# Two-layer encoder: latent attention, long convolution and gated feed-forward

A Trainium2 kernel in Tile, and a series of changes to it. Each change is traced through the code, then its result is given.

Most fp32 matmul operands are split into a float32r `hi` (copied on ScalarE) and a remainder `lo` (subtracted on VectorE or GpSimd), and `mm3` adds three matmuls into one PSUM tile. Projection weights stream from DRAM through three `raw` slots into `hip` and `lop` slots; most activations live in one-tag `heap` slots of 128 by 272 fp32. An opening loop computes the first three projections of layer 0 in four 512-column steps, after which `drive` interleaves generators for attention pairs, convolution groups and tables with the main projection stream. The feed-forward then runs in chunks: `gate_up` of one chunk is written before `down` of the previous one. Tile derives the semaphores and slot waits from the tile accesses, and `chain` adds only scheduling-order edges.

## The inputs

The reference program's inputs, by name, type and shape:

~~~text
x: float32 [1, 256, 2048]
meta_tokens: float32 [16, 2048]
norm_mix_g: float32 [2, 2048]
w_in: float32 [2, 2048, 3904]
q_lat_g: float32 [2, 512]
kv_lat_g: float32 [2, 256]
w_uq: float32 [2, 512, 1536]
w_ukv: float32 [2, 256, 2048]
q_norm_g: float32 [2, 192]
k_norm_g: float32 [2, 192]
conv_w: float32 [2, 3, 3072]
conv_b: float32 [2, 3072]
filt_w1: float32 [2, 33, 64]
filt_b1: float32 [2, 64]
filt_freq1: float32 [2, 64]
filt_w2: float32 [2, 64, 64]
filt_b2: float32 [2, 64]
filt_freq2: float32 [2, 64]
filt_w3: float32 [2, 64, 2048]
hy_skip: float32 [2, 1024]
attn_out_g: float32 [2, 1024]
hy_out_g: float32 [2, 1024]
w_out: float32 [2, 2048, 2048]
norm_ffn_g: float32 [2, 2048]
w_gate: float32 [2, 2048, 5632]
w_up: float32 [2, 2048, 5632]
w_down: float32 [2, 5632, 2048]
~~~

## The kernel

This version passes the check below. Parts that the changes do not touch are left out, as marked.

~~~python
import math
from contextlib import ExitStack
import concourse.bass as bass
import concourse.tile as tile
from concourse import mybir
from concourse.masks import make_identity
from concourse._compat import with_exitstack
F32 = mybir.dt.float32
F32R = mybir.dt.float32r
AF = mybir.ActivationFunctionType
ALU = mybir.AluOpType
AX = mybir.AxisListType
P = 128
T = 272
NM = 16
KT = 16
NL = 2
DFF_T = 44
FF_CHUNKS = ((0, 11), (11, 11), (22, 11), (33, 11))
HEADS = 8
EPS = 1e-6
SCALE = 192.0 ** -0.5
C_GM, C_GF, C_GQL, C_GKL = 0, 16, 32, 36
C_QN, C_QR, C_QRS, C_KN, C_KR, C_KRS = 38, 39, 40, 41, 42, 43
C_W0, C_W1, C_W2, C_CB = 44, 68, 92, 116
C_AG, C_HG = 140, 148
C_B1, C_F1, C_B2, C_F2 = 156, 157, 158, 159
C_T0 = 160
NP = 161
TS = 306
NR = 18
RAW_BUFS = 3
SPLIT_W = 1024
SPLIT_BUFS = 5
HEAP = 107
GB = 3
CHAINS = ("dma", "hi", "lo")
PREP = 2
NEARLY = 2
QV = 3
SCHED = (
    dict(lat=1, nets=0, pair=(4, 4, 11, 11), tab=16, conv=(14, 15, 17, 18), gq=1, gp=2, gt=3, gl=1, gw=2, gm=1, gf=3, gk=2, gu=3, gy=2, uw=(1,), fe=1),
    dict(lat=0, nets=0, pair=(2, 6, 9, 11), tab=14, conv=(12, 17, 17, 22), gq=2, gp=2, gt=1, gl=1, gw=2, gm=1, gf=1, gk=2, gu=2, gy=2, uw=(), fe=1),
)
@with_exitstack
def tile_hybrid_encoder(ctx: ExitStack, tc: tile.TileContext, a: dict):
    nc = tc.nc
    PS = bass.MemoryType.PSUM
    cpool = ctx.enter_context(tc.tile_pool(name="cpool", bufs=1))
    heap = ctx.enter_context(tc.tile_pool(name="heap", bufs=HEAP))
    rawp = ctx.enter_context(tc.tile_pool(name="rawp", bufs=RAW_BUFS))
    hip = ctx.enter_context(tc.tile_pool(name="hip", bufs=SPLIT_BUFS))
    lop = ctx.enter_context(tc.tile_pool(name="lop", bufs=SPLIT_BUFS))
    smallp = ctx.enter_context(tc.tile_pool(name="smallp", bufs=24))
    remp = ctx.enter_context(tc.tile_pool(name="remp", bufs=4))
    psg = ctx.enter_context(tc.tile_pool(name="psg", bufs=GB, space=PS))
    psa = ctx.enter_context(tc.tile_pool(name="psa", bufs=8 - GB, space=PS))
    MM = nc.tensor.matmul
    TR = nc.tensor.transpose
    chains = {}
    def chain(key, bi):
        if key in CHAINS:
            if key in chains:
                tc.add_manual_dep(
                    bi.ins, chains[key],
                    mybir.DependencyInfo(mybir.DependencyClass.NoSync, mybir.DependencyReason.DATA),
                    reason="stream order")
            chains[key] = bi.ins.name
        return bi
    uid = [0]
    def nm(s):
        uid[0] += 1
        return f"{s}_{uid[0]}"
    def HT(name, dt=F32):
        return heap.tile([P, T], dt, tag="t1", name=nm(name))
    def SM(name):
        return smallp.tile([P, 1], F32, tag="s1", name=nm(name))
    def PG(name):
        return psg.tile([P, 512], F32, tag="g", name=nm(name))
    def PA(name):
        return psa.tile([P, 512], F32, tag="a", name=nm(name))
    ident = cpool.tile([P, P], F32, name="ident")
    make_identity(nc, ident)
    ones = cpool.tile([P, P], F32, name="ones")
    nc.gpsimd.memset(ones, 1.0)
    epsb = cpool.tile([P, 1], F32, name="epsb")
    nc.gpsimd.memset(epsb, EPS)
    par = cpool.tile([P, NL * NP], F32, name="par")
    nc.scalar.dma_start(out=par, in_=a["par"])
    cosT = cpool.tile([P, T], F32, name="cosT")
    sinT = cpool.tile([P, T], F32, name="sinT")
    def pc(l, c):
        return par[:, l * NP + c : l * NP + c + 1]
    hq = [cpool.tile([P, 4, T], F32, name=f"h{q}") for q in range(4)]
    h = [hq[m // 4][:, m % 4, :] for m in range(KT)]
    def split(hi, lo, src, g=None, chained=False, pool=False):
        if g is None:
            h_ = nc.scalar.copy(out=hi, in_=src)
            l_ = (nc.gpsimd if pool else nc.vector).tensor_tensor(
                out=lo, in0=src, in1=hi.bitcast(F32), op=ALU.subtract)
            if chained:
                chain("hi", h_)
                if not pool:
                    chain("lo", l_)
        else:
            nc.scalar.activation(hi, src, AF.Copy, scale=g)
            nc.vector.scalar_tensor_tensor(
                out=lo, in0=src, scalar=g, in1=hi.bitcast(F32), op0=ALU.mult, op1=ALU.subtract
            )
    def load(src, rows, width, name):
        t = HT(name)
        nc.sync.dma_start(out=t[:rows, :width], in_=src)
        return t
    def load_raw(src, ncols, name):
        raw = rawp.tile([P, 2048], F32, tag="raw", name=nm(name))
        chain("dma", nc.sync.dma_start(out=raw[:, :ncols], in_=src))
        return raw
    class Parts:
        def __init__(self, src, ncols, name, pool=()):
            self.tiles, self.name = [], name
            if src is None:
                return
            raw = load_raw(src, ncols, name)
            for c in range(0, ncols, SPLIT_W):
                self.more(raw, c, min(SPLIT_W, ncols - c), c // SPLIT_W in pool)
        def more(self, raw, c, w, pool=False):
            o = c % SPLIT_W
            if o == 0:
                hi = hip.tile([P, SPLIT_W], F32R, tag="hi", name=nm(self.name + "h"))
                lo = lop.tile([P, SPLIT_W], F32R, tag="lo", name=nm(self.name + "l"))
                self.tiles.append((hi, lo))
            hi, lo = self.tiles[-1]
            split(hi[:, o : o + w], lo[:, o : o + w], raw[:, c : c + w], chained=True, pool=pool)
        def at(self, c, n=P):
            hi, lo = self.tiles[c // SPLIT_W]
            o = c % SPLIT_W
            return hi[:, o : o + n], lo[:, o : o + n]
    def mm3(ps, lh, ll, rh, rl, first, last):
        MM(ps, lhsT=lh, rhs=rh, start=first, stop=False)
        MM(ps, lhsT=lh, rhs=rl, start=False, stop=False)
        MM(ps, lhsT=ll, rhs=rh, start=False, stop=last)
    def gemm_tile(ps, src, nk, xs, t0, name, pool=()):
        parts = Parts(src, nk * P, name, pool)
        for k in range(nk):
            wh, wl = parts.at(k * P)
            xh, xl = xs[k]
            mm3(ps[:, : T - t0], wh, wl, xh[:, t0:T], xl[:, t0:T], k == 0, k == nk - 1)
    def rstd(acc, n, t0, name, more=None):
        w = slice(t0, T)
        ps = PA(name + "s")
        MM(ps[:, : T - t0], lhsT=ones, rhs=acc[:, w], start=True, stop=more is None)
        if more is not None:
            MM(ps[:, : T - t0], lhsT=ones, rhs=more[:, w], start=False, stop=True)
        t = HT(name + "r")
        rsqrt(t, HT(name + "r0"), HT(name + "m"), ps[:, : T - t0], w, n)
        return t
    def rsqrt(t, r0, m, psw, w, n):
        nc.scalar.activation(t[:, w], psw, AF.Ln, bias=epsb[:, 0:1], scale=1.0 / n)
        nc.scalar.activation(r0[:, w], t[:, w], AF.Exp, scale=-0.5)
        nc.vector.tensor_scalar(out=m[:, w], in0=psw, scalar1=1.0 / n, scalar2=EPS,
                                op0=ALU.mult, op1=ALU.add)
        nc.scalar.activation(t[:, w], r0[:, w], AF.Square)
        nc.vector.scalar_tensor_tensor(out=t[:, w], in0=t[:, w], scalar=-0.5, in1=m[:, w],
                                       op0=ALU.mult, op1=ALU.mult)
        nc.vector.scalar_tensor_tensor(out=t[:, w], in0=t[:, w], scalar=1.5, in1=r0[:, w],
                                       op0=ALU.add, op1=ALU.mult)
    class Sum2:
        def __init__(self, name):
            self.acc = self.more = None
            self.name = name
        def add(self, src, t0=0, eng=None, pool_sq=False):
            w = slice(t0, T)
            sq = HT(self.name + "q")
            if pool_sq:
                nc.gpsimd.tensor_tensor(out=sq[:, w], in0=src, in1=src, op=ALU.mult)
            else:
                nc.scalar.activation(sq[:, w], src, AF.Square)
            if self.acc is None:
                self.acc = sq
            else:
                (eng or nc.gpsimd).tensor_tensor(out=self.acc[:, w], in0=self.acc[:, w], in1=sq[:, w], op=ALU.add)
    class Normed:
        def __init__(self, l, gcol, t0, name):
            self.l, self.gcol, self.t0, self.name = l, gcol, t0, name
            self.x = []
            self.sum = Sum2(name)
        def split(self, m):
            w = slice(self.t0, T)
            hi, lo = HT(self.name + "h", F32R), HT(self.name + "l", F32R)
            split(hi[:, w], lo[:, w], h[m][:, w], pc(self.l, self.gcol + m))
            self.x.append((hi, lo))
        def square(self, m):
            self.sum.add(h[m][:, self.t0 : T], self.t0)
        def add(self, m):
            self.split(m)
            self.square(m)
        def rstd(self):
            return rstd(self.sum.acc, 2048, self.t0, self.name, self.sum.more)
    TWO_PI = 2.0 * math.pi
    TP_HI = 6.28125
    TP_LO = TWO_PI - TP_HI
    MAGIC = 1.5 * 2.0 ** 23
    last_fn = [None]
    def ln_exp_tables():
        with tc.issue_after(last_fn[0].ins):
            nc.scalar.preload_act_table_set("natural_log_exp_and_others")
    fw = cpool.tile([64, NL * P], F32, name="fw")
    zT = cpool.tile([64, T], F32, name="zT")
    st = [[cpool.tile([P, TS], F32R, name=f"st{i}_{l}") for i in range(2)] for l in range(NL)]
    def sine(ps, l, cb, cf):
        x, k = HT("sx"), HT("sk")
        x, k = x[:64], k[:64]
        nc.vector.tensor_scalar(out=x, in0=ps, scalar1=pc(l, cb)[:64], scalar2=pc(l, cf)[:64],
                                op0=ALU.add, op1=ALU.mult)
        nc.vector.tensor_scalar(out=k, in0=x, scalar1=1.0 / TWO_PI, scalar2=MAGIC,
                                op0=ALU.mult, op1=ALU.add)
        nc.vector.tensor_scalar(out=k, in0=k, scalar1=MAGIC, scalar2=None, op0=ALU.subtract)
        nc.vector.scalar_tensor_tensor(out=x, in0=k, scalar=-TP_HI, in1=x, op0=ALU.mult, op1=ALU.add)
        nc.vector.scalar_tensor_tensor(out=x, in0=k, scalar=-TP_LO, in1=x, op0=ALU.mult, op1=ALU.add)
        nc.vector.tensor_scalar(out=x, in0=x, scalar1=3.1415925, scalar2=-3.1415925,
                                op0=ALU.min, op1=ALU.max)
        last_fn[0] = nc.scalar.activation(k, x, AF.Sin)
        return k
    def filter_nets():
        h1, h2 = [], []
        for l in range(NL):
            ps = PA("f1")
            MM(ps[:64, :T], lhsT=fw[:33, l * P : l * P + 64], rhs=zT[:33], start=True, stop=True)
            h1.append(sine(ps[:64, :T], l, C_B1, C_F1))
        yield
        for l in range(NL):
            ps = PA("f2")
            MM(ps[:64, :T], lhsT=fw[:64, l * P + 64 : (l + 1) * P], rhs=h1[l], start=True, stop=True)
            h2.append(sine(ps[:64, :T], l, C_B2, C_F2))
        ln_exp_tables()
        yield
        for l in range(NL):
            st1, st2 = st[l]
            nc.gpsimd.memset(st1.bitcast(F32), 0.0)
            nc.gpsimd.memset(st2.bitcast(F32), 0.0)
            for d, e, n in ((0, 0, 265), (265, 256, 9), (288, 265, 7), (297, 265, 7)):
                src, o = h2[l][:, e : e + n], slice(d, d + n)
                nc.scalar.copy(out=st1[:64, o], in_=src)
                nc.scalar.copy(out=st2[:64, o], in_=src)
                nc.vector.tensor_tensor(out=st1[64:, o], in0=src, in1=st1[:64, o].bitcast(F32), op=ALU.subtract)
        yield
    nx = Normed(0, C_GM, 0, "nm")
    pre = [PG("pre") for _ in range(3)]
    raws = [rawp.tile([P, 2048], F32, tag="raw", name=nm("first")) for _ in range(3)]
    for q in range(4):
        for m in ((0, 2), (2, 4)) if q == 0 else ((0, 4),):
            nc.sync.dma_start(out=hq[q][:, m[0] : m[1], :], in_=a["xT"][:, 4 * q + m[0] : 4 * q + m[1], :])
            if m[0] == 0:
                for b in range(3):
                    nc.sync.dma_start(out=raws[b][:, 512 * q : 512 * (q + 1)],
                                      in_=a["w_in"][0, b][:, 512 * q : 512 * (q + 1)])
    nc.scalar.preload_act_table_set("natural_log_exp_and_others")
    parts = [Parts(None, 0, "pre") for _ in range(3)]
    odd = Sum2("nm")
    for q in range(4):
        for m in range(4 * q, 4 * q + 4):
            nx.split(m)
        for b in range(3):
            parts[b].more(raws[b], 512 * q, 512, b == PREP)
        for m in range(4 * q, 4 * q + 4):
            if m % 2:
                odd.add(h[m], 0, nc.gpsimd, True)
            else:
                nx.sum.add(h[m], 0, nc.vector)
        for k in range(4 * q, 4 * q + 4):
            for b in range(3):
                wh, wl = parts[b].at(k * P)
                mm3(pre[b][:, :T], wh, wl, nx.x[k][0], nx.x[k][1], k == 0, k == KT - 1)
    nx.sum.more = odd.acc
    nc.scalar.dma_start(out=fw, in_=a["fw"])
    nc.scalar.dma_start(out=zT[:33], in_=a["zT"])
    nc.scalar.dma_start(out=cosT, in_=a["cosT"])
    nc.scalar.dma_start(out=sinT, in_=a["sinT"])
    CH = ((0, 128), (128, 240), (240, 272))
    def drive(fill, threads):
        live, todo = [], sorted(threads, key=lambda x: x[0])
        i = 0
        done = False
        while not done or live or todo:
            if not done:
                done = next(fill, "end") == "end"
            while todo and (todo[0][0] <= i or done):
                live.append(todo.pop(0)[1])
            live = [t for t in live if next(t, "end") != "end"]
            i += 1
    for l in range(NL):
        last = l == NL - 1
        sched = SCHED[l]
        def gap(key):
            for _ in range(sched[key]):
                yield
        q0 = NM if last else 0
        w = slice(q0, T)
        NT = T - q0
        qch = ((16, 144), (144, 272)) if last else ((16, 144), (144, 272), (0, 16))
        r1 = nx.rstd()
        xs = nx.x
        def w_in(b, t0, name):
            if l == 0 and b < 3:
                return pre[b]
            ps = (PA if l == 0 and b < 7 else PG)(name)
            gemm_tile(ps, a["w_in"][l, b], KT, xs, t0, name, sched["uw"] if name == "u" else ())
            return ps
        def latent(b0, n, t0, name, raws=None, s=None, pss=None):
            w = slice(t0, T)
            raws = [] if raws is None else raws
            s = s or Sum2(name)
            for i in range(n):
                ps = pss[i] if pss else w_in(b0 + i, t0, name)
                c = HT(name + "c")
                nc.vector.tensor_tensor(out=c[:, w], in0=ps[:, : T - t0], in1=r1[:, w], op=ALU.mult)
                s.add(c[:, w], t0)
                raws.append(c)
            return raws, s
        def latent_norm(raws, s, t0, gcol, width, name):
            w = slice(t0, T)
            r = rstd(s.acc, width, t0, name)
            out = []
            for i, c in enumerate(raws):
                nc.vector.scalar_tensor_tensor(out=c[:, w], in0=c[:, w], scalar=pc(l, gcol + i),
                                               in1=r[:, w], op0=ALU.mult, op1=ALU.mult)
                hi, lo = HT(name + "h", F32R), HT(name + "l", F32R)
                split(hi[:, w], lo[:, w], c[:, w])
                out.append((hi, lo))
            return out
        SW = ((0, 32), (32, 0), (64, 96), (96, 64))
        def rope_tables(cg, cgs):
            cg_, sg_ = HT("cg"), HT("sg")
            nc.gpsimd.tensor_scalar(out=cg_, in0=cosT, scalar1=pc(l, cg), scalar2=None, op0=ALU.mult)
            nc.gpsimd.tensor_scalar(out=sg_, in0=sinT, scalar1=pc(l, cgs), scalar2=None, op0=ALU.mult)
            return cg_, sg_
        def rope(src, tabs, t0):
            w = slice(t0, T)
            xsw, o = HT("rs"), HT("ro")
            for d, s in SW:
                nc.scalar.copy(out=xsw[d : d + 32, w], in_=src[s : s + 32])
            nc.vector.tensor_tensor(out=o[:, w], in0=src, in1=tabs[0][:, w], op=ALU.mult)
            nc.gpsimd.tensor_tensor(out=xsw[:, w], in0=xsw[:, w], in1=tabs[1][:, w], op=ALU.mult)
            nc.gpsimd.tensor_tensor(out=o[:, w], in0=o[:, w], in1=xsw[:, w], op=ALU.add)
            return o
# ... lines 346 to 382 left out
        def latents():
            at["qla"] = latent_norm(qlc, qls, q0, C_GQL, 512, "ql")
            ktab = rope_tables(C_KR, C_KRS)
            at["qtab"] = rope_tables(C_QR, C_QRS)
            krot = rope(kr, ktab, 0)
            khi, klo = HT("krh", F32R), HT("krl", F32R)
            split(khi, klo, krot)
            at["krot"] = (khi, klo)
            at["krsq"] = HT("krsq")
            nc.scalar.activation(at["krsq"], kr, AF.Square)
            yield
        def softmax(ps, n, rk, rq, name):
            mx, sm = SM("mx"), SM("sm")
            p = HT(name)
            nc.vector.tensor_tensor(out=p[:n], in0=ps[:n, :T], in1=rk[:n], op=ALU.mult)
            nc.vector.tensor_reduce(out=mx[:n], in_=p[:n], axis=AX.X, op=ALU.max)
            nc.vector.tensor_scalar(out=mx[:n], in0=mx[:n], scalar1=rq[1][:n], scalar2=None, op0=ALU.mult)
            nc.scalar.activation(p[:n], p[:n], AF.Exp, bias=mx[:n], scale=rq[0][:n], accum_out=sm[:n])
            nc.vector.reciprocal(out=sm[:n], in_=sm[:n])
            nc.vector.tensor_scalar(out=p[:n], in0=p[:n], scalar1=sm[:n], scalar2=None, op0=ALU.mult)
            return p
        def pair(pr):
            parts = Parts(a["w_qk"][l, pr], 2048, "wq")
            pst = []
# ... lines 407 to 414 left out
            def head_evict(ps, gcol, sqr, half, t0, name):
                w = slice(t0, T)
                hi, lo, sq = HT(name + "h", F32R), HT(name + "l", F32R), HT(name + "s")
                nc.scalar.activation(sq[:, w], ps, AF.Square)
                split(hi[:, w], lo[:, w], ps, pc(l, gcol))
                hs = slice(64 * half, 64 * half + 64)
                nc.gpsimd.tensor_tensor(out=sq[hs, w], in0=sq[hs, w], in1=sqr[hs, w], op=ALU.add)
                return hi, lo, sq
# ... lines 423 to 434 left out
            for j in range(2):
# ... lines 436 to 439 left out
                ke.append(head_evict(ps[:, :T], C_KN, at["krsq"], j, 0, "kn"))
            yield from gap("gq")
            nq = len(qch)
            rk = [rstd(ke[j][2], 192, 0, "kn") for j in range(2)]
            ps = PA("qn")
            for j in range(2):
                for c, (s0, s1) in enumerate(qch):
                    o = j * nq + c
                    s1 = max(s1, s0 + P)
                    MM(ps[:, o : o + 1], lhsT=qe[j][2][:, s0:s1], rhs=ones[:, :1], start=True, stop=True)
            rq, rqn = HT("rq"), HT("rqn")
            rsqrt(rq, HT("rqt"), HT("rqm"), ps[:, : 2 * nq], slice(0, 2 * nq), 192)
            nc.vector.tensor_scalar(out=rqn[:, : 2 * nq], in0=rq[:, : 2 * nq], scalar1=-SCALE, scalar2=None, op0=ALU.mult)
            nc.vector.tensor_scalar(out=rq[:, : 2 * nq], in0=rq[:, : 2 * nq], scalar1=SCALE, scalar2=None, op0=ALU.mult)
            yield from gap("gp")
            def scores(j):
                ps_ = []
                kh, kl = ke[j][:2]
                qh, ql = qe[j][:2]
                for c, (s0, s1) in enumerate(qch):
# ... lines 460 to 462 left out
                    pw = ps[:n, :T]
                    MM(pw, lhsT=qr[j][:, s0:s1], rhs=at["krot"][0], start=True, stop=False)
                    MM(pw, lhsT=qr[j][:, s0:s1], rhs=at["krot"][1], start=False, stop=False)
                    mm3(pw, qh[:, s0:s1], ql[:, s0:s1], kh, kl, False, True)
                    ps_.append(softmax(ps, n, rk[j], (rq[:, o : o + 1], rqn[:, o : o + 1]), "p"))
                return ps_
# ... lines 469 to 485 left out
            def outp(j, pt):
# ... lines 487 to 489 left out
                for c, (c0, c1) in enumerate(CH[:2]):
                    n = c1 - c0
                    mm3(po[:, :NT], vs[c][pr][0][:n, o], vs[c][pr][1][:n, o], pt[c][0][:n, w], pt[c][1][:n, w],
                        c == 0, False)
                MM(po[:, :NT], lhsT=vs[2][pr][0][:96, o], rhs=pt[2][0][:96, w], start=False, stop=True)
                hi, lo = HT("mh", F32R), HT("ml", F32R)
                sum_a.add(po[:, :NT], q0)
                split(hi[:, w], lo[:, w], po[:, :NT], pc(l, C_AG + hd))
                amix[hd] = (hi, lo)
            p0 = scores(0)
# ... lines 500 to 510 left out
        def stream_tile(j, b, t0):
            ps = w_in(b, t0, "u")
            w = slice(t0, T)
            u, c = HT("u"), HT("uc")
            nc.vector.tensor_tensor(out=u[:, w], in0=ps[:, : T - t0], in1=r1[:, w], op=ALU.mult)
            nc.scalar.activation(c[:, w], u[:, w], AF.Identity, scale=pc(l, C_W1 + j), bias=pc(l, C_CB + j))
            nc.vector.scalar_tensor_tensor(out=c[:, t0 + 1 : T], in0=u[:, t0 : T - 1], scalar=pc(l, C_W0 + j),
                                           in1=c[:, t0 + 1 : T], op0=ALU.mult, op1=ALU.add)
            nc.vector.scalar_tensor_tensor(out=c[:, t0 : T - 1], in0=u[:, t0 + 1 : T], scalar=pc(l, C_W2 + j),
                                           in1=c[:, t0 : T - 1], op0=ALU.mult, op1=ALU.add)
            return c
        def hyena_in():
            for i in range(8):
                x1 = stream_tile(8 + i, 7 + 2 * i, 0)
                yield
                v = stream_tile(16 + i, 8 + 2 * i, 0)
                nc.gpsimd.tensor_tensor(out=v, in0=v, in1=x1, op=ALU.mult)
                vvs[i] = v
                yield
            for i in range(8):
                x0s[i] = stream_tile(i, 23 + i, q0 - 2 if q0 else 0)
                yield
# ... lines 533 to 535 left out
        def conv_tables():
            W = (256, 256, 256, 128)
            def loads(src, rows, widths, name):
                out, c = [], 0
                for wd in widths:
                    out.append((load(src[:rows, c : c + wd], rows, wd, name), wd))
                    c += wd
                return out
            def table(raws, name):
                out = []
                for raw, wd in raws:
                    hi, lo = HT(name + "h", F32R), HT(name + "l", F32R)
                    split(hi[:, :wd], lo[:, :wd], raw[:, :wd])
                    out.append((hi, lo))
                return out
            def rem_table(raws):
                out = []
                for raw, wd in raws:
                    t = HT("fr", F32R)
                    nc.scalar.copy(out=t[:96, :wd], in_=raw[:96, :wd])
                    nc.vector.tensor_tensor(out=t[64:96, :wd], in0=raw[64:96, :wd],
                                            in1=t[64:96, :wd].bitcast(F32), op=ALU.subtract)
                    out.append(t)
                return out
            r0 = loads(a["dft"], P, (256,) * 5, "ftw")
            yield from gap("gt")
            r1_ = loads(a["rdft"], 96, W, "frw")
            ft["main"] = table(r0, "ft")
            yield from gap("gt")
            r0 = loads(a["idft"], P, (T,) * 5, "itw")
            ft["rem"] = rem_table(r1_)
            yield from gap("gt")
            ft["inv"] = table(r0, "it")
            yield
        FT = {"R0": (((0, 0, 0),), (0, 0)), "R1": (((0, P, 1),), (0, P)),
# ... lines 571 to 573 left out
              "PB": (((4, 0, 0), (4, P, 1)), (3, 0))}
        def dft(ps, name, sig, first=True, last_=True):
            main, rem = sig
            blocks, (ri, ro) = FT[name]
            for x, (i, o, c) in enumerate(blocks):
                th, tl = ft["main"][i]
                sh, sl = main[c]
                mm3(ps, th[:, o : o + P], tl[:, o : o + P], sh[:, :256], sl[:, :256],
                    first and x == 0, False)
            MM(ps, lhsT=ft["rem"][ri][:96, ro : ro + P], rhs=rem[:96, :256], start=False, stop=last_)
        def rem_tile(name):
            t = HT(name, F32R)
            nc.gpsimd.memset(t.bitcast(F32)[:96, :256], 0.0)
            return t
        def rem_split(t, src, cs):
            nc.scalar.copy(out=t[0:NR, cs], in_=src)
            nc.scalar.copy(out=t[64 : 64 + NR, cs], in_=src)
            nc.vector.tensor_tensor(out=t[32 : 32 + NR, cs], in0=src, in1=t[0:NR, cs].bitcast(F32), op=ALU.subtract)
        def conv_group(g):
# ... lines 593 to 597 left out
            skip = load(a["skip"][l, g], NR, 256, "skip")
            yield from gap("gl")
            def parts_of(t, name):
                hi, lo = HT(name + "h", F32R), HT(name + "l", F32R)
                split(hi[:, :256], lo[:, :256], t[:, :256])
                return hi, lo
            w3 = []
            for op, x, y in ((ALU.add, wf, wb), (ALU.subtract, wb, wf)):
                t = HT("w3s")
                nc.gpsimd.tensor_tensor(out=t[:, :256], in0=x[:, :256], in1=y[:, :256], op=op)
                w3.append(t)
            yield from gap("gw")
            w3 = [parts_of(t, "w3") for t in w3]
            yield from gap("gm")
            def filt(c0, n):
                ps = PA("h")
                for x, (hi, lo) in enumerate(w3):
                    o = ps[:n, x * 256 : (x + 1) * 256]
                    MM(o, lhsT=st1[:, c0 : c0 + n], rhs=hi[:, :256], start=True, stop=False)
                    MM(o, lhsT=st2[:, c0 : c0 + n], rhs=lo[:, :256], start=False, stop=True)
                return ps
            fs = ([], [])
# ... lines 620 to 641 left out
            for lst, (d, r) in zip((am, bm), fs):
                for op in (ALU.add, ALU.subtract):
                    t = HT("av")
                    (nc.gpsimd if op == ALU.add else (nc.gpsimd if sched["fe"] else nc.vector)).tensor_tensor(out=t[:, :256], in0=d[:, :256], in1=r[:, :256], op=op)
                    lst.append(t)
            yield from gap("gf")
            am, bm = ([parts_of(t, "k") for t in x] for x in (am, bm))
            arem, brem = rem_tile("ar"), rem_tile("br")
# ... lines 650 to 652 left out
            for i in range(2):
                vv = vvs[2 * g + i]
                f, r = HT("vf"), remp.tile([P, NR], F32, tag="r1", name=nm("vr"))
# ... lines 656 to 661 left out
                folded.append((f, r))
            yield from gap("gk")
            A, B = (am, arem), (bm, brem)
            ker = {}
            for names in (("R0", "I0"), ("R1", "I1"), ("P",)):
                ps = PA("K" + names[0])
                for x, name in enumerate(names):
                    o = ps[:, x * 256 : (x + 1) * 256]
                    if name == "P":
                        dft(o, "PA", A, True, False)
                        dft(o, "PB", B, False, True)
                    else:
                        dft(o, name, B if x else A)
# ... lines 675 to 694 left out
            U = (um, urem)
            yield from gap("gu")
            ys = []
            def ysplit(y):
                hi, lo = HT("yh", F32R), HT("yl", F32R)
                split(hi[:, :256], lo[:, :256], y[:, :256])
                ys.append((hi, lo))
            for j in range(2):
# ... lines 703 to 718 left out
            ysplit(t)
            yield from gap("gy")
            for i in range(2):
                m = 2 * g + i
# ... lines 723 to 730 left out
                hi, lo = HT("mh", F32R), HT("ml", F32R)
                split(hi[:, w], lo[:, w], y[:, w], pc(l, C_HG + m))
                ymix[m] = (hi, lo)
            yield
        def add_res(m, ps, r):
            psw = ps[:, :NT]
            nc.vector.tensor_tensor(out=psw, in0=psw, in1=r[:, w], op=ALU.mult)
            nc.vector.tensor_tensor(out=h[m][:, w], in0=h[m][:, w], in1=psw, op=ALU.add)
        def fill():
            yield from hyena_in()
            r_a = rstd(sum_a.acc, 1024, q0, "ra")
            for m in range(KT):
                ps = PG("wo")
                gemm_tile(ps, a["w_out"][l, 0, m], 8, amix, q0, "wo")
                add_res(m, ps, r_a)
                yield
        threads = [(sched["lat"], latents())] + [(t0, pair(p)) for p, t0 in enumerate(sched["pair"])]
        if not last:
            threads.append((sched["nets"], filter_nets()))
        threads.append((sched["tab"], conv_tables()))
        threads += [(t0, conv_group(g)) for g, t0 in enumerate(sched["conv"])]
        drive(fill(), threads)
        r_y = rstd(sum_y.acc, 1024, q0, "ry")
# ... lines 754 to 762 left out
        def gate_up(c):
            f0, fn = FF_CHUNKS[c]
            for f in range(f0, f0 + fn):
                pg = PG("fg")
                gemm_tile(pg, a["w_gate"][l, f], KT, xf, q0, "wg")
                pu = PG("fu")
                gemm_tile(pu, a["w_up"][l, f], KT, xf, q0, "wu")
                t, u = HT("gt"), HT("up")
                nc.vector.tensor_tensor(out=t[:, w], in0=pg[:, :NT], in1=r2[:, w], op=ALU.mult)
                last_fn[0] = nc.scalar.activation(t[:, w], t[:, w], AF.Silu)
                nc.vector.tensor_tensor(out=u[:, w], in0=pu[:, :NT], in1=r2[:, w], op=ALU.mult)
                nc.gpsimd.tensor_tensor(out=t[:, w], in0=t[:, w], in1=u[:, w], op=ALU.mult)
                hi, lo = HT("ah", F32R), HT("al", F32R)
                split(hi[:, w], lo[:, w], t[:, w])
                acts[f] = (hi, lo)
        nx = None if last else Normed(l + 1, C_GM, 0, "nm")
        def down(c, final):
            f0, fn = FF_CHUNKS[c]
            for m in range(KT):
                ps = PG("fd")
                gemm_tile(ps, a["w_down"][l, m][:, f0 * P : (f0 + fn) * P], fn,
                          [acts[f] for f in range(f0, f0 + fn)], q0, "wd")
                nc.vector.tensor_tensor(out=h[m][:, w], in0=h[m][:, w], in1=ps[:, :NT], op=ALU.add)
                if final:
                    if last:
                        nc.sync.dma_start(out=a["out"][m], in_=h[m][:, w])
                    else:
                        nx.add(m)
        nch = len(FF_CHUNKS)
        gate_up(0)
        for c in range(1, nch):
            gate_up(c)
            down(c - 1, False)
        if not last:
            ln_exp_tables()
        down(nch - 1, True)
def host_layout(inp):
    import numpy as np
# ... lines 801 to 805 left out
    def blocks(w, nk):
        k, m = w.shape
        return np.ascontiguousarray(
            w.reshape(nk, P, m // P, P).transpose(2, 1, 0, 3).reshape(m // P, P, nk * P))
    hy = 832
    cols = [np.arange(512, 640), np.arange(640, 768), np.tile(np.arange(768, 832), 2)]
# ... lines 812 to 843 left out
    for l in range(NL):
        q = par[:, l]
        def put(c, v):
            v = v.reshape(-1, P).T
            q[:, c : c + v.shape[1]] = v
        def dup(v):
            return np.tile(v, 2)
# ... lines 851 to 886 left out
    o["cosT"] = np.ascontiguousarray(np.tile(np.cos(ang).T, (2, 1))).astype(f)
    o["sinT"] = np.ascontiguousarray(np.tile((np.sin(ang) * sgn).T, (2, 1))).astype(f)
# ... lines 889 to 908 left out
    C, S = np.cos(an), np.sin(an)
# ... lines 910 to 913 left out
    def blocks_of(rows):
# ... lines 915 to 918 left out
        for lay in ("RIIR", "RR  ", "  II"):
            pair = []
            for d in range(2):
                b = np.zeros((len(rows), P))
                for x, kind in enumerate(lay):
                    if kind == "R":
                        b[:, 32 * x : 32 * x + 17] = c * (even if d == 0 else ~even)
                    elif kind == "I":
                        b[:, 32 * x : 32 * x + 17] = s_ * (~even if d == 0 else even)
                pair.append(b)
            top.append(pair)
        return top
    m = blocks_of(up)
# ... lines 932 to 943 left out
    WC = (C * cf / n).T
    WS = (S * cf / n).T
# ... lines 946 to 953 left out
def kernel(**inputs):
    import numpy as _np
    import concourse.bacc as _bacc
    import concourse.tile as _tile
    from concourse import mybir as _mybir
    from concourse.bass_utils import run_bass_kernel_spmd as _run
# ... lines 960 to 962 left out
    for name, arr in arrays.items():
        aps[name] = nc.dram_tensor(name, arr.shape, _mybir.dt.from_np(arr.dtype), kind="ExternalInput").ap()
    aps["out"] = nc.dram_tensor("out", (KT, P, 256), _mybir.dt.float32, kind="ExternalOutput").ap()
    with _tile.TileContext(nc, schedule_with_timeline_sim=True) as tc:
        tile_hybrid_encoder(tc, aps)
    r = _run(nc, [arrays], core_ids=[0])
# ... lines 969 to 971 left out
~~~

## The check

Each version is built for the chip and then run in the instruction-level simulator with its race detector on. The run must end, and the outputs must be finite and agree with the reference within bounds. A version can fail by a data race (a PSUM bank conflict among them), a semaphore race, a deadlock, NaN or inf, wrong values, a read of memory that it has not written, or a refusal by the build. The simulator fills memory that was never written with NaN and refuses most reads of bytes that still belong to an earlier tile. Tile gives a tile its slot at its first write; tiles of one tag take their slots in the order in which the code first writes them, while other ready work may be reordered; a deadlock over slots is found when the kernel is built.

## Change 1, to the kernel above

~~~diff
--- before.py
+++ after.py
@@ -16,7 +16,7 @@
 KT = 16
 NL = 2
 DFF_T = 44
-FF_CHUNKS = ((0, 11), (11, 11), (22, 11), (33, 11))
+FF_CHUNKS = ((0, 16), (16, 16), (32, 12))
 HEADS = 8
 EPS = 1e-6
 SCALE = 192.0 ** -0.5
@@ -30,9 +30,9 @@
 TS = 306
 NR = 18
 RAW_BUFS = 3
-SPLIT_W = 1024
-SPLIT_BUFS = 5
-HEAP = 107
+SPLIT_W = 512
+SPLIT_BUFS = 6
+HEAP = 112
 GB = 3
 CHAINS = ("dma", "hi", "lo")
 PREP = 2
@@ -124,13 +124,10 @@
             for c in range(0, ncols, SPLIT_W):
                 self.more(raw, c, min(SPLIT_W, ncols - c), c // SPLIT_W in pool)
         def more(self, raw, c, w, pool=False):
-            o = c % SPLIT_W
-            if o == 0:
-                hi = hip.tile([P, SPLIT_W], F32R, tag="hi", name=nm(self.name + "h"))
-                lo = lop.tile([P, SPLIT_W], F32R, tag="lo", name=nm(self.name + "l"))
-                self.tiles.append((hi, lo))
-            hi, lo = self.tiles[-1]
-            split(hi[:, o : o + w], lo[:, o : o + w], raw[:, c : c + w], chained=True, pool=pool)
+            hi = hip.tile([P, SPLIT_W], F32R, tag="hi", name=nm(self.name + "h"))
+            lo = lop.tile([P, SPLIT_W], F32R, tag="lo", name=nm(self.name + "l"))
+            split(hi[:, :w], lo[:, :w], raw[:, c : c + w], chained=True, pool=pool)
+            self.tiles.append((hi, lo))
         def at(self, c, n=P):
             hi, lo = self.tiles[c // SPLIT_W]
             o = c % SPLIT_W
~~~

The change cuts weight splits into 512-column tiles, makes `more` allocate a new `hi`/`lo` pair on every call, sets `SPLIT_BUFS` to 6 and `HEAP` to 112, and regroups `FF_CHUNKS` as 16, 16 and 12. Two things are to be checked: whether every `at` lookup lands on columns that a `more` call wrote, and whether 112 `heap` slots hold `xf`, two chunks of `acts` and the temporaries.

Each `more` call appends one pair and writes `hi[:, :w]` and `lo[:, :w]`. `at` takes entry `c // SPLIT_W` at offset `c % SPLIT_W`. The constructor steps `c` by 512, so piece i is entry i. `gemm_tile` asks for `nk * P` columns with `nk` 16, 12 or 8: four, three or two full pieces. The opening loop calls `more` at `512 * q` with width 512 before it reads `k` from 4q to 4q + 3, and for those `k * P // 512` is q. `pair` splits 2048 columns, again four full pieces. Each printed lookup meets written columns.

`xf` is 16 pairs, 32 slots, and `r2` is one. `gate_up(1)` is written before `down(0)`, so two chunks of 16 pairs, 64 slots, are live together, and `t` and `u` bring the count to 99 of 112. `gate_up(2)` follows `down(0)`, which reads chunk 0 and, with `final` false, makes no `HT` call, so those slots come free. The other phases make the same `HT` calls as the kernel above, which runs with 107 slots.

The five added slots cost 5440 bytes per partition, while `hip` and `lop` shrink from 40960 to 24576. The build still fits. Of six slots a `pair` takes four; the other two carry a `gemm_tile`, whose matmuls for `k` 0 to 3 release piece 0 before piece 2 needs a slot.

Verdict: it passes the check.

Result: the version passed the check.

## Change 2, to the kernel above

~~~diff
--- before.py
+++ after.py
@@ -16,7 +16,7 @@
 KT = 16
 NL = 2
 DFF_T = 44
-FF_CHUNKS = ((0, 11), (11, 11), (22, 11), (33, 11))
+FF_CHUNKS = ((0, 16), (16, 16), (32, 12))
 HEADS = 8
 EPS = 1e-6
 SCALE = 192.0 ** -0.5
@@ -30,9 +30,9 @@
 TS = 306
 NR = 18
 RAW_BUFS = 3
-SPLIT_W = 1024
-SPLIT_BUFS = 5
-HEAP = 107
+SPLIT_W = 512
+SPLIT_BUFS = 6
+HEAP = 112
 GB = 3
 CHAINS = ("dma", "hi", "lo")
 PREP = 2
~~~

The change alters constants only: `SPLIT_W` becomes 512, `SPLIT_BUFS` 6 and `HEAP` 112, and `FF_CHUNKS` becomes three chunks of 16, 16 and 12. Two things are to be checked: whether the `o == 0` branch in `more` gives each 512-column piece the tile that `at` returns, and whether six `hip` and `lop` slots let `pair` and `gemm_tile` proceed without a circular wait.

`more` computes `o = c % SPLIT_W` and allocates when `o == 0`. Its callers pass `c` as 0, 512, 1024 or 1536: the constructor steps by 512, and the opening loop passes `512 * q`. So `o` is 0 on every call, each call appends one pair, and all 512 columns are written because the widths 2048, 1536 and 1024 are multiples of 512. `at(k * P)` takes entry `k // 4`, the piece that holds those columns.

`pair` splits 2048 columns into four pieces, which leaves two of six slots. `gemm_tile` has no `yield`: its matmuls follow its own `Parts` directly. Its matmuls for `k` 0 to 3 read piece 0 alone and come first in the accumulation, so piece 0 is released without piece 2 having a slot. Two free slots therefore carry a four-piece `gemm_tile` to its end.

A second `pair` writes its pieces after the first one's in tag order, so it waits for the earlier readers and they do not read its pieces. The `hi` and `lo` chains also point only backwards in the code. No circle closes. In the feed-forward `xf`, `r2`, two chunks of 16 pairs, `t` and `u` take 99 of 112 `heap` slots, and the other phases keep the `HT` calls that run with 107.

Verdict: it passes the check.

Result: the version passed the check.

## Change 3, on top of change 1

~~~diff
--- before.py
+++ after.py
@@ -16,7 +16,7 @@
 KT = 16
 NL = 2
 DFF_T = 44
-FF_CHUNKS = ((0, 16), (16, 16), (32, 12))
+FF_CHUNKS = ((0, 11), (11, 11), (22, 11), (33, 11))
 HEADS = 8
 EPS = 1e-6
 SCALE = 192.0 ** -0.5
@@ -32,15 +32,15 @@
 RAW_BUFS = 3
 SPLIT_W = 512
 SPLIT_BUFS = 6
-HEAP = 112
+HEAP = 108
 GB = 3
 CHAINS = ("dma", "hi", "lo")
 PREP = 2
 NEARLY = 2
 QV = 3
 SCHED = (
-    dict(lat=1, nets=0, pair=(4, 4, 11, 11), tab=16, conv=(14, 15, 17, 18), gq=1, gp=2, gt=3, gl=1, gw=2, gm=1, gf=3, gk=2, gu=3, gy=2, uw=(1,), fe=1),
-    dict(lat=0, nets=0, pair=(2, 6, 9, 11), tab=14, conv=(12, 17, 17, 22), gq=2, gp=2, gt=1, gl=1, gw=2, gm=1, gf=1, gk=2, gu=2, gy=2, uw=(), fe=1),
+    dict(lat=1, nets=0, pair=(4, 4, 11, 11), tab=16, conv=(14, 15, 17, 18), gq=1, gp=2, gt=3, gl=1, gw=2, gm=1, gf=3, gk=2, gu=3, gy=2, uw=(1, 3), fe=1),
+    dict(lat=0, nets=0, pair=(2, 6, 9, 11), tab=14, conv=(12, 17, 17, 22), gq=2, gp=2, gt=1, gl=1, gw=2, gm=1, gf=1, gk=2, gu=2, gy=2, uw=(1,), fe=1),
 )
 @with_exitstack
 def tile_hybrid_encoder(ctx: ExitStack, tc: tile.TileContext, a: dict):
~~~

The change restores four `FF_CHUNKS` of 11, lowers `HEAP` to 108, and widens `uw` so that more `lo` pieces of the "u" weights are computed on `nc.gpsimd`. Two things are to be checked: whether `lo` pieces written outside the "lo" chain are still ordered against their readers and slot reuse, and whether 108 `heap` slots cover the peak of live tiles in both layers.

With 512-column pieces a "u" weight has pieces 0 to 3, so `uw=(1, 3)` sends two `lo` subtractions per tile to `nc.gpsimd` in layer 0, and `uw=(1,)` sends one in layer 1. `chain` adds a `NoSync` edge, which is a scheduling order only. The data order comes from the accesses: ScalarE writes `hi`, GpSimd reads `raw` and `hi` and writes `lo`, the matmuls read `lo`, and the slot's next owner waits for all of them. The Trainium skill's PSUM page bars GpSimd from PSUM; these three operands lie in SBUF. The remaining chain edges run backwards in code order, so skipping a piece closes no loop.

In the feed-forward, `xf` takes 32 slots, two chunks of 11 pairs take 44, and `r2`, `t` and `u` take three: 79 of 108. Elsewhere, neither `Parts` nor `uw` makes an `HT` call, so both layers write the same `heap` tiles in the same order as the kernel above, whose pool has 107 slots. With one slot more, a waiting tile needs one release fewer. Both layers fit.

Verdict: it passes the check.

Result: the version passed the check.

## Change 4, on top of change 1

~~~diff
--- before.py
+++ after.py
@@ -16,7 +16,7 @@
 KT = 16
 NL = 2
 DFF_T = 44
-FF_CHUNKS = ((0, 16), (16, 16), (32, 12))
+FF_CHUNKS = ((0, 11), (11, 11), (22, 11), (33, 11))
 HEADS = 8
 EPS = 1e-6
 SCALE = 192.0 ** -0.5
@@ -30,9 +30,9 @@
 TS = 306
 NR = 18
 RAW_BUFS = 3
-SPLIT_W = 512
-SPLIT_BUFS = 6
-HEAP = 112
+SPLIT_W = 1024
+SPLIT_BUFS = 5
+HEAP = 107
 GB = 3
 CHAINS = ("dma", "hi", "lo")
 PREP = 2
~~~

The change returns `FF_CHUNKS`, `SPLIT_W`, `SPLIT_BUFS` and `HEAP` to four chunks of 11, 1024, 5 and 107, while `more` keeps allocating a new tile pair on every call. Two things are to be checked: whether `at` finds, for every `k` of the opening `pre` matmuls, columns that `more` wrote, and whether five `hip` and `lop` slots suffice for the pairs the opening loop allocates.

The opening loop calls `parts[b].more(raws[b], 512 * q, 512, b == PREP)` for q from 0 to 3. Each call appends a 1024-column pair and writes `hi[:, :512]` and `lo[:, :512]` only. `at` takes entry `c // 1024`. For q = 0, `k` 0 to 3 reads entry 0 at offsets 0 to 384, which are written. For q = 1, `k = 4` gives `c = 512`: entry 0 again, offset 512. Columns 512 to 1023 of that pair are written by no line, since the second half went to columns 0 to 511 of entry 1.

So the first matmul for `k = 4`, `b = 0` reads unwritten columns of the first `preh` tile. `k` 8 to 11 would also take wrong weights from entry 1, but `pre[0]` accumulates in `k` order, so `k = 4` comes first.

Five slots do not stop the build. At q = 1 the sixth pair waits for an entry 0, whose last readers, `k` 4 to 7, need none of the new pairs. The pairs of q = 2 and 3 are read by no matmul, so they give their slots back after the splits. The kernel therefore starts and then meets the unwritten columns.

Verdict: it reads memory that it has not written, or goes out of bounds.

Result: the version read memory that it had not written, or went out of bounds.

~~~text
RuntimeError: Attempt to read data for sbuf tensor preh_15_145 (id: 33) accessed memory that's uninitialized
~~~

## Change 5, on top of change 3

~~~diff
--- before.py
+++ after.py
@@ -16,7 +16,7 @@
 KT = 16
 NL = 2
 DFF_T = 44
-FF_CHUNKS = ((0, 11), (11, 11), (22, 11), (33, 11))
+FF_CHUNKS = ((0, 16), (16, 16), (32, 12))
 HEADS = 8
 EPS = 1e-6
 SCALE = 192.0 ** -0.5
@@ -30,9 +30,9 @@
 TS = 306
 NR = 18
 RAW_BUFS = 3
-SPLIT_W = 512
-SPLIT_BUFS = 6
-HEAP = 108
+SPLIT_W = 1024
+SPLIT_BUFS = 5
+HEAP = 107
 GB = 3
 CHAINS = ("dma", "hi", "lo")
 PREP = 2
~~~

The change sets `FF_CHUNKS` to 16, 16 and 12, `SPLIT_W` to 1024, `SPLIT_BUFS` to 5 and `HEAP` to 107, leaving `more` and the `uw` entries as they are. Two things are to be checked: whether 107 `heap` slots hold `xf`, two chunks of `acts` and the temporaries, and whether the tile index and offset in `at` match the pieces that the opening 512-column `more` calls append.

`xf` holds 16 pairs, 32 slots, and `r2` one. `gate_up(1)` is written before `down(0)`, so chunks 0 and 1, 16 pairs each, hold 64 together, and `t` and `u` add two: 99 of 107. `gate_up(2)` comes after `down(0)`, whose matmuls free chunk 0 without any `HT` call. The feed-forward fits.

The opening loop passes `more` a width of 512 at `c = 512 * q`, and `more` appends a pair on each call, filling only columns 0 to 511 of 1024. Entry q thus holds the weights of `k` 4q to 4q + 3. `at`, however, divides by 1024: `k * P // 1024` is `k // 8`. For `k = 4` it returns entry 0 at offset 512, the half that no instruction wrote.

After the four good steps of q = 0, the first matmul of `k = 4`, `b = 0` takes as `lhsT` columns 512 to 639 of the first `preh` tile. Later, `k` 8 to 11 would read entry 1's weights of `k` 4 to 7, but the accumulation into `pre[0]` reaches `k = 4` first. The read is of memory never written.

Verdict: it reads memory that it has not written, or goes out of bounds.

Result: the version read memory that it had not written, or went out of bounds.

~~~text
RuntimeError: Attempt to read data for sbuf tensor preh_15_145 (id: 33) accessed memory that's uninitialized
~~~
